# A change to a kernel

A Trainium2 kernel in Tile for eight cores. Each change is traced through the code before it is run; then its result is given, and at the end why.

## The inputs

From the reference program:

~~~python
D_MODEL = 1024
BATCH = 1
SEQ = 2048
DEPTH = 1
GRID_W = 64
CTX_LEN = 256
EPS = 1e-6
HGRN_HEADS = 4
HGRN_DK = 128
HGRN_DV = 128
HGRN_W = HGRN_HEADS * HGRN_DK
HGRN_VW = HGRN_HEADS * HGRN_DV
HGRN_CHUNK = 64
SGU_HEADS = 4
SGU_HEAD_DIM = 128
SGU_W = SGU_HEADS * SGU_HEAD_DIM
SGU_CHUNK = 128
ROWS_PER_CHUNK = SGU_CHUNK // GRID_W
MIX_W = HGRN_VW + SGU_W
IN_W = 3 * HGRN_W + 2 * HGRN_VW + 2 * SGU_W
SPLIT_POINTS = (HGRN_W, 2 * HGRN_W, 3 * HGRN_W, 3 * HGRN_W + HGRN_VW,
                3 * HGRN_W + 2 * HGRN_VW, 3 * HGRN_W + 2 * HGRN_VW + SGU_W)
N_GROUPS = 4
EXPERTS_PER_GROUP = 8
N_EXPERTS = N_GROUPS * EXPERTS_PER_GROUP
TOP_K = 2
D_EXPERT = 512
MOE_BLOCK = 128
kernel_name = 'hybrid_hgrn2_sgu_hmoe_dit'
_first_inputs = setup_float32
_narrow_inputs = setup_float32
~~~

The reference program's inputs, by name, type and shape, before any split over the cores:

~~~text
x: bfloat16 [1, 2048, 1024]
c: bfloat16 [1, 1024]
ctx: bfloat16 [1, 256, 1024]
c_ctx: bfloat16 [1024]
norm1: bfloat16 [1, 1024]
norm2: bfloat16 [1, 1024]
w_mod: bfloat16 [1, 1024, 6144]
b_mod: bfloat16 [1, 6144]
w_in: bfloat16 [1, 1024, 3584]
lb_logits: bfloat16 [1, 2, 512]
hgrn_norm: bfloat16 [1, 512]
sgu_norm: bfloat16 [1, 512]
sgu_w: bfloat16 [1, 4, 128, 128]
sgu_b: bfloat16 [1, 4, 128]
w_out: bfloat16 [1, 1024, 1024]
w_group: bfloat16 [1, 1024, 4]
b_group: bfloat16 [1, 4]
w_router: bfloat16 [1, 1024, 32]
b_router: bfloat16 [1, 32]
w_gate: bfloat16 [1, 32, 1024, 512]
w_up: bfloat16 [1, 32, 1024, 512]
w_down: bfloat16 [1, 32, 512, 1024]
final_norm: bfloat16 [1024]
~~~

## The kernel

This version passes the check below. Parts that the changes do not touch are left out, as marked.

~~~python
import numpy as np
import ml_dtypes
import concourse.bass as bass
import concourse.tile as tile
from concourse import mybir
from concourse.libnrt import PhysicalAddress, get_dma_mask_from_physical, logical_to_physical_core_id
from concourse.kernels.custom_comms.mesh import tile_mesh_allgather_device, tile_mesh_alltoall_device
BF = mybir.dt.bfloat16
F32 = mybir.dt.float32
I32 = mybir.dt.int32
U32 = mybir.dt.uint32
U16 = mybir.dt.uint16
ALU = mybir.AluOpType
ACT = mybir.ActivationFunctionType
RG = [list(range(8))]
EPS = 1e-6
CAP = 384
NB = CAP // 128
PAIR = 64
HALF = CAP // 2
LIMIT_E, LIMIT_H, LIMIT_P = CAP, HALF, PAIR
NL = 13
BLOCKS = [[(3 * e + b, 128 * b, 128) for b in range(3)] for e in range(3)] + \
    [[(9, 0, 128), (10, 128, 64), (11, HALF, 128), (12, HALF + 128, 64)]]
N_EXP = 32
ROUND128 = 1.5 * 2.0 ** 30
from concourse.dve_ops import TENSOR_MUL_SAT
ALL = ("core_a", "core_b", "hbm")
def input_shard_spec():
    return {
        "x": (None, ALL, None),
        "w_gate": (None, None, None, None),
    }
def _consts():
# ... lines 35 to 38 left out
    A = ((ch_t == ch_i) & (t <= i)).astype(np.float32) - ((ch_t == ch_i) & (t % 64 <= 31)).astype(np.float32)
    lim = np.where(ch_i < 3, 64 * (ch_i + 1) + 31, 255)
    KT = ((t > i) & (t <= lim)).astype(np.float32)
    r = [64 * m + 31 for m in range(4)]
    G = np.stack([(np.arange(n) <= r[m]) for m in range(4)], 1).astype(np.float32)
    tt = np.arange(n)
    D = np.stack([(tt > r[0]) & (tt <= r[1]), (tt > r[1]) & (tt <= r[2]), (tt > r[2]) & (tt <= r[3]),
# ... lines 46 to 53 left out
    def add(name, a):
        nonlocal off
        a = np.asarray(a, np.float32)
        assert a.shape[0] == 128
        cols[name] = (off, a.shape[1])
        off += a.shape[1]
        parts.append(a)
# ... lines 61 to 79 left out
    add("M1", same & (p[:, None] >= p[None, :]))
    add("IOTA", np.broadcast_to(p[None, :], (128, 128)))
    tr = np.arange(16)
    add("RTF", np.broadcast_to(tr[None], (128, 16)))
# ... lines 84 to 94 left out
def kernel(tc, ins, outs):
# ... lines 96 to 104 left out
    V, S, G_, T = nc.vector, nc.scalar, nc.gpsimd, nc.tensor
    H = nc.dram_tensor("h2_all", [2048, 1024], BF)
    YS = nc.dram_tensor("y_send", [1024, 1024], BF)
    with tc.sbuf_pool(name="base", bufs=1) as base, tc.psum_pool(name="psum", bufs=8) as psp, \
            tc.sbuf_pool(name="wts", bufs=12) as wp:
        def ps(dt=F32):
            return psp.tile([128, 512 if dt == F32 else 1024], dt, name="bank", tag="bank")
        def chunk(k):
            return wp.tile([128, k, 4096 // k], BF, name="wchunk", tag="wchunk")
        cb = base.tile([128, cnp.shape[1]], BF, name="cb")
        def C(name, lo=0, n=None):
            o, w = cols[name]
            return cb[:, o + lo:o + (w if n is None else lo + n)]
        tc.keep_in_program_order(S.preload_act_table_set("exp_and_others"))
        SY = mybir.DependencyInfo(mybir.DependencyClass.Sync, mybir.DependencyReason.DATA)
        chain = []
        def ld(out, in_, w=3, after=None):
            d = nc.sync.dma_start(out=out, in_=in_)
            if len(chain) >= w:
                tc.add_manual_dep(d.ins, chain[-w].ins.name, SY, reason="pace")
            if after is not None:
                tc.add_manual_dep(d.ins, after.ins.name, SY, reason="after")
            chain.append(d)
            return d
        x_sb = base.tile([128, 2, 1024], BF, name="x_sb")
        zt = base.tile([128, 256], BF, name="zt")
        G_.memset(zt[:], 0.0)
        pg = base.tile([128, 4], BF, name="pg")
        epst = base.tile([128, 1], F32, name="epst")
        V.memset(epst[:], EPS)
        malls = {nm: base.tile([128, 8, 2 * nj], F32, name="mall" + nm) for nm, nj in (("a", 2), ("b", 4))}
        rcv = base.tile([128, 8, 2, 66], BF, name="rcv")
        rcv2 = base.tile([128, 2, 8, 64], BF, name="rcv2")
        idr = base.tile([128, 8, 8], BF, name="idr")
        bvec = base.tile([128, 5, 8], BF, name="bvec")
        from contextlib import ExitStack
        late_stack = ExitStack()
        with tc.sbuf_pool(name="pa", bufs=1) as pa:
            zs = ExitStack()
            pz = zs.enter_context(tc.sbuf_pool(name="pz", bufs=1))
            rows = pa.tile([128, 128], BF, name="rows")
            rowc = pa.tile([16, 128], BF, name="rowc")
            ctx_sb = pz.tile([128, 2, 1024], BF, name="ctx_sb")
            wma = wp.tile([128, 8, 256], BF, name="wma", tag="wchunk")
            wcx = pz.tile([128, 8, 320], BF, name="wcx")
# ... lines 150 to 163 left out
            ET = mybir.EngineType
# ... lines 165 to 169 left out
            def xch(i, out_, in_, **kw):
                n = cc.remote_dma_broadcast_einops(out_, in_, remote_sem=cc.sems[i], **kw)
                cc.wait_inc(cc.sems[i], n, acquire=[out_])
# ... lines 173 to 175 left out
            def idle0(n):
                for _ in range(n):
                    T.matmul(w0[:, 0:128], C("I"), C("I"), start=True, stop=True)
            idle0(13)
            sg = pa.tile([128, 16], F32, name="sg")
            S.activation(sg[:], rC[:, 0:16], ACT.Tanh, scale=0.5)
            sil = pa.tile([128, 2, 8], BF, name="sil")
            silt = pa.tile([128, 16], F32, name="silt")
# ... lines 184 to 186 left out
            mod = pa.tile([128, 2, 48], F32, name="mod")
            def modsend(nm, w, nj):
                mps = ps()
                for j in range(nj):
                    for k in range(8):
                        T.matmul(mps[:, 2 * j:2 * j + 2], w[:, k, j * 128:(j + 1) * 128], sil[:, :, k],
                                 start=(k == 0), stop=(k == 7))
                mloc = pa.tile([128, 2 * nj], F32, name="mloc" + nm)
                V.tensor_copy(mloc[:], mps[:, 0:2 * nj])
                xch("ab".index(nm), malls[nm][:], mloc[:], repeat="R p f -> S p R f")
            def modrecv(nm, nj, b0):
                for a in range(2):
                    V.tensor_tensor(mod[:, a, b0:b0 + 8 * nj].rearrange("p (r j) -> p r j", r=8),
                                    malls[nm][:].rearrange("p r (j a) -> p a r j", a=2)[:, a],
                                    vec[:, 48 + b0:48 + b0 + 8 * nj].rearrange("p (r j) -> p r j", r=8), ALU.add)
# ... lines 202 to 206 left out
            vec = pa.tile([128, 96], F32, name="vec")
            V.tensor_copy(vec[:], rT[:, 0:96])
            h1T = pa.tile([128, 8, 256], BF, name="h1T")
            hcT = pz.tile([128, 8, 256], BF, name="hcT")
            A1 = pa.tile([128, 2, 8], F32, name="A1")
            hh = nc.sync.snap(pid // 2)
            eh = nc.sync.snap(pid % 2)
            W = {}
            def ldw(nm, src, w=3):
                W[nm] = chunk(8)
                for k in range(0, 8, 4):
                    ld(W[nm][:, k:k + 4], src[:, k:k + 4], w=w)
# ... lines 219 to 226 left out
            wsg = pa.tile([128, 4, 128], BF, name="wsg")
            bsg = pa.tile([128, 4, 128], BF, name="bsg")
            wr = base.tile([128, 8, 36], BF, name="wr")
            brow = base.tile([1, 36], BF, name="brow")
# ... lines 231 to 238 left out
            def ldw_small(nm, src):
                W[nm] = chunk(8)
                for k in range(0, 8, 4):
                    ld(W[nm][:, k:k + 4], src[:, k:k + 4])
                    if small:
                        ld(*small.pop(0), w=4)
# ... lines 245 to 251 left out
            def rms(src, ncol, tag):
                ssq = pa.tile([128, 1], F32, name="ssq" + tag)
                junk = pa.tile([128, 1024], BF, name="junk", tag="junk", bufs=1)
                S.activation(junk[:, 0:ncol], src, ACT.Square, scale=ncol ** -0.5, accum_out=ssq[:])
                r = pa.tile([128, 1], F32, name="rst" + tag)
                S.activation(r[:], ssq[:], ACT.Ln, bias=epst[:])
                S.activation(r[:], r[:], ACT.Exp, scale=-0.5)
                return r
            def norm1a(nm, src):
                xn = pz.tile([128, 2, 1024], BF, name="xn", tag="xn", bufs=1)
                for t in range(2):
                    r = rms(src[:, t], 1024, f"n1{nm}{t}")
                    V.tensor_scalar(xn[:, t], src[:, t], r[:], None, ALU.mult)
                return xn
            def norm1t(xn, fill=0):
                tps = [ps(BF) for k2 in range(2)]
                for t in range(2):
                    for k in range(8):
                        o = k % 4 * 256 + t * 128
                        T.transpose(tps[k // 4][:, o:o + 128], xn[:, t, k * 128:(k + 1) * 128], C("I"))
                    if t == 0:
                        idle0(fill)
                return tps
            def norm1b(tps, dst, a):
                for kk in range(4):
                    for k2 in range(2):
                        k = k2 * 4 + kk
                        tp = tps[k2]
                        if k2 == 0:
                            V.tensor_scalar(dst[:, k], tp[:, kk * 256:(kk + 1) * 256], A1[:, a, k:k + 1],
                                            mod[:, a, k:k + 1], ALU.mult, ALU.add)
                        else:
                            S.activation(dst[:, k], tp[:, kk * 256:(kk + 1) * 256], ACT.Identity,
                                         scale=A1[:, a, k:k + 1], bias=mod[:, a, k:k + 1])
# ... lines 286 to 290 left out
            def log_gates(zps, lf, lk, n):
                ab = pz.tile([128, 512], F32, name="ab", tag="ab", bufs=2)
                S.activation(ab[:, 0:n], zps, ACT.Abs)
                S.activation(ab[:, 0:n], ab[:, 0:n], ACT.Exp, scale=-1.0)
                S.activation(ab[:, 0:n], ab[:, 0:n], ACT.Ln, bias=1.0)
                V.scalar_tensor_tensor(lf, zps, 0.0, ab[:, 0:n], ALU.min, ALU.subtract)
                V.tensor_tensor(lk, lf, zps, ALU.subtract)
            lf = pz.tile([128, 2, 2, 512], BF, name="lf")
            lk = pz.tile([128, 2, 2, 512], BF, name="lk")
            def zmm(d, t):
                z = ps()
                for k in range(8):
                    T.matmul(z[:], h1T[:, k, t * 128:(t + 1) * 128], W["zf" if d == 0 else "zb"][:, k],
                             start=(k == 0), stop=(k == 7))
                return z
# ... lines 306 to 313 left out
            vt = pa.tile([128, 2, 512], BF, name="vt")
            vz = pz.tile([128, 2, 4, 2, 128], BF, name="vz")
            G_.memset(vz[:].rearrange("p a b c d -> p (a b c d)"), 0.0)
            for t in range(2):
                z = ps()
# ... lines 319 to 324 left out
            lfc = pz.tile([128, 2, 256], BF, name="lfc")
            lkc = pz.tile([128, 2, 256], BF, name="lkc")
            ic = pz.tile([128, 2, 64], BF, name="ic")
# ... lines 328 to 336 left out
            sgq = pa.tile([128, 2], F32, name="sgq")
            def vmm(t):
                z = ps()
                for k in range(8):
                    T.matmul(z[:], h1T[:, k, t * 128:(t + 1) * 128], W["v"][:, k], start=(k == 0), stop=(k == 7))
                V.tensor_copy(vraw[:, t], z[:])
            gp = ps()
            first = True
            for d in range(2):
                for h in range(4):
                    for t in range(2):
                        T.matmul(gp[:, (d * 4 + h) * 8:(d * 4 + h + 1) * 8], lf[:, d, t, h * 128:(h + 1) * 128],
                                 C(f"C{d}{t}"), start=first, stop=(d == 1 and h == 3 and t == 1), skip_group_check=True)
                        first = False
            gx = pa.tile([128, 2, 4, 8], F32, name="gx")
            S.activation(gx[:].rearrange("p a b c -> p (a b c)"), gp[:, 0:64], ACT.Exp)
            kt = pz.tile([128, 2, 2, 512], BF, name="kt")
# ... lines 354 to 362 left out
            ktc = pz.tile([128, 2, 256], BF, name="ktc")
# ... lines 364 to 379 left out
            st = pz.tile([128, 2, 8, 64], F32, name="st")
# ... lines 381 to 383 left out
            spt = pa.tile([128, 2, 4, 3, 128], BF, name="spt")
            snd = pz.tile([128, 8, 2, 66], BF, name="snd")
            for d in range(2):
                for h in range(4):
# ... lines 388 to 393 left out
                    if pool:
                        us = pz.tile([128, 512], F32, name="ab", tag="ab", bufs=2)
# ... lines 396 to 400 left out
                    if pool:
                        G_.tensor_copy(sv[:, 0], u(0))
                        two = lambda a: a.rearrange("p (a b) -> p a b", a=2)
                        for n in (1, 2, 3):
                            o_ = two(sv[:, n]) if n < 3 else so
                            G_.tensor_tensor(o_, two(sv[:, n - 1]), gx[:, d, h, 3 + n:4 + n].unsqueeze(2).to_broadcast([128, 2, 64]),
                                             ALU.mult)
                            G_.tensor_tensor(o_, o_, two(u(n)), ALU.add)
                        continue
                    S.copy(sv[:, 0], u(0))
# ... lines 411 to 426 left out
            bg = pa.tile([128, 1024], BF, name="bg")
            b1 = pa.tile([128, 1024], BF, name="b1")
            b2 = pa.tile([128, 1024], BF, name="b2")
            def brow_(v, dst, copy=None):
                for n in range(2):
                    bp = ps()
                    for kk in range(4):
                        T.matmul(bp[:, kk * 128:(kk + 1) * 128],
                                 bvec[:, v, n * 4 + kk:n * 4 + kk + 1].to_broadcast([128, 128]), C("I"), start=True, stop=True)
                    (copy or S.copy)(dst[:, n * 512:(n + 1) * 512], bp[:])
            qT = pa.tile([128, 4, 256], BF, name="qT")
            E = pa.tile([128, 2, 4, 2, 2, 128], BF, name="E")
            qd = pa.tile([128, 2, 4, 256], BF, name="qd")
            qc = pa.tile([128, 2, 4, 256], BF, name="qc")
            def factors(d):
                for h in range(4):
                    ep = ps()
                    hs = slice(h * 128, h * 128 + 128)
                    for t in range(2):
                        T.matmul(ep[:, t * 256:(t + 1) * 256], lf[:, d, t, hs], C(f"AA{d}"), start=(t == 0), stop=False,
                                 skip_group_check=True)
                        T.matmul(ep[:, t * 256 + 128:(t + 1) * 256], lk[:, d, t, hs], C("I"), start=False, stop=(t == 1),
                                 skip_group_check=True)
                    S.activation(E[:, d, h].rearrange("p a b c -> p (a b c)"), ep[:], ACT.Exp)
            factors(0)
            for h2_ in range(2):
# ... lines 453 to 459 left out
                if h2_ == 0:
                    brow_(0, bg)
            def scale_wo(eng, n, kk):
                eng.tensor_tensor(wo[n][:, kk:kk + 2], wo[n][:, kk:kk + 2],
                                  bg[:, n * 512:(n + 1) * 512].unsqueeze(1).to_broadcast([128, 2, 512]), ALU.mult)
            for kk in (4, 6):
                scale_wo(G_, 0, kk)
            for kk in (4, 6):
                scale_wo(G_, 1, kk)
            factors(1)
            sps = [ps() for _ in range(4)]
# ... lines 471 to 474 left out
            for sp_ in sps:
                S.copy(sp_[:].rearrange("p (a b) -> p a b", a=2), zt[:].unsqueeze(1).to_broadcast([128, 2, 256]))
            ups = []
            for h2_ in range(2):
# ... lines 479 to 485 left out
            for t in range(2):
                S.activation(gv[:, t], vraw[:, t], ACT.Gelu_apprx_tanh)
                jq = pa.tile([128, 1024], BF, name="junk", tag="junk", bufs=1)
# ... lines 489 to 496 left out
            snd2 = pz.tile([128, 8, 2, 64], BF, name="snd2")
            V.tensor_copy(snd2[:].rearrange("p r d e -> p d r e"), st[:])
            xch(3, rcv2[:], snd2[:], rearrange="R P S d e -> S P d R e")
            sc = pa.tile([128, 2, 2, 4, 128], BF, name="sc")
            for d in range(2):
                for t in range(2):
                    sp_ = sps[2 * d + t]
                    for h in range(4):
                        for a in range(4):
                            hi = (a % 2 == 1) == (d == 0)
                            c0 = (a // 2) * 64 + (a % 2) * 32 if hi else (a // 2) * 64
                            n = 32 if hi else 64
                            T.matmul(sp_[32 * a:32 * a + 32, h * 128 + c0:h * 128 + c0 + n],
                                     E[:, d, h, t, 1, 32 * a:32 * a + 32],
                                     qd[:, d, h, t * 128 + c0:t * 128 + c0 + n],
                                     start=False, stop=(h == 3 and a == 3), skip_group_check=True,
                                     tile_position=(0, 32 * a))
                    V.tensor_tensor(sc[:, d, t], sp_[:].rearrange("p (a b) -> p a b", a=4),
                                    C(f"M{d}").unsqueeze(1).to_broadcast([128, 4, 128]), ALU.mult)
            for d in range(2):
                for h in range(4):
                    G_.tensor_tensor(qc[:, d, h].rearrange("p (n i) -> p n i", n=4),
                                     qd[:, d, h].rearrange("p (n i) -> p n i", n=4),
                                     gx[:, d, h, 0:4].unsqueeze(2).to_broadcast([128, 4, 64]), ALU.mult)
            WE = []
            def load_expert(e, after=None, later=0):
                g_ = chunk(8)
                u_ = chunk(8)
                d_ = chunk(4)
                ex = nc.sync.snap(pid + 8 * e)
                todo = []
                for t_, nm in ((g_, "w_gate"), (u_, "w_up"), (d_, "w_down")):
                    kk = t_.shape[1]
                    src = ins[nm][0, bass.ds(ex, 1)].rearrange("e (k p) f -> p e k f", p=128)
                    for hf in range(2):
                        sl = slice(hf * kk // 2, (hf + 1) * kk // 2)
                        todo.append((t_[:, sl].unsqueeze(1), src[:, :, sl]))
                for i, a in enumerate(todo[:6 - later]):
                    ld(*a, w=3 if e < 2 and i + e > 1 else 2, after=after)
                WE.append((g_, u_, d_))
                return todo[6 - later:]
            load_expert(0)
            load_expert(1)
            def zero_rows(z, **kw):
                ld(YS[z * 256:(z + 1) * 256, :].rearrange("(p a) (c f) -> p (a c) f", p=128, c=4),
                   zt[:].unsqueeze(1).to_broadcast([128, 8, 256]), w=3, **kw)
            for z in range(3):
                zero_rows(z)
            held = load_expert(2, later=6)
            zs.close()
            ls = ExitStack()
            pl = ls.enter_context(tc.sbuf_pool(name="pl", bufs=1, reuse_waits="tile"))
            pr = late_stack.enter_context(tc.sbuf_pool(name="pr", bufs=1, side="right", reuse_waits="tile"))
            x2 = pr.tile([128, 2, 1024], BF, name="x2")
            bc = pr.tile([128, 2, 1024], BF, name="bc")
            h2 = pr.tile([128, 2, 1024], BF, name="h2")
            h2T = pr.tile([128, 2, 8, 128], BF, name="h2T")
            wst = pl.tile([128, 4, 128], BF, name="wst")
            tp = ps(BF)
            for h in range(4):
                T.transpose(tp[:, h * 128:(h + 1) * 128], wsg[:, h], C("I"))
            V.tensor_copy(wst[:].rearrange("p a b -> p (a b)"), tp[:, 0:512])
            sgl = pa.tile([128, 4, 256], BF, name="sgl")
            hgain = pa.tile([128, 4], F32, name="hgain")
            V.tensor_scalar(hgain[:], vec[:, 40:44], 0.5, None, ALU.mult)
            scale_wo(G_, 1, 2)
            for n, kk in ((0, 0), (0, 2), (1, 0)):
                scale_wo(V, n, kk)
            for nm in ("g",):
                for h2_ in range(2):
                    qp = ps()
                    for hh_ in range(2):
                        h = h2_ * 2 + hh_
                        for k in range(8):
                            T.matmul(qp[:, hh_ * 256:(hh_ + 1) * 256], W[nm][:, k, h * 128:(h + 1) * 128], h1T[:, k],
                                     start=(k == 0), stop=(k == 7))
                    if True:
                        th = pl.tile([128, 512], BF, name="th", tag="th", bufs=2)
                        S.activation(th[:], qp[:], ACT.Tanh, scale=0.5)
                        tg = pl.tile([128, 512], BF, name="tg", tag="tg", bufs=2)
                        V.scalar_tensor_tensor(tg[:], th[:], 1.0, qp[:], ALU.add, ALU.mult)
                        for hh_ in range(2):
                            h = h2_ * 2 + hh_
                            V.tensor_scalar(sgl[:, h], tg[:, hh_ * 256:(hh_ + 1) * 256], hgain[:, h:h + 1], None, ALU.mult)
            tc.keep_in_program_order(S.preload_act_table_set("natural_log_exp_and_others"))
            mixT = pl.tile([128, 8, 256], BF, name="mixT")
            S.activation(sgq[:], sgq[:], ACT.Ln, bias=epst[:])
            S.activation(sgq[:], sgq[:], ACT.Exp, scale=-0.5)
            for t in range(2):
# ... lines 586 to 589 left out
            for h in range(4):
# ... lines 591 to 605 left out
                o2 = pl.tile([128, 256], BF, name="o2", tag="o2", bufs=4)
# ... lines 607 to 612 left out
            lnv = pl.tile([128, 4, 256], F32, name="lno")
            rro = pl.tile([128, 4, 256], BF, name="rro")
            for h in range(4):
                T.matmul(ops[h][:, 256:512], C("ONE"), o2s[h][:], start=True, stop=True, skip_group_check=True)
                S.activation(lnv[:, h], ops[h][:, 256:512], ACT.Ln, bias=epst[:])
                S.activation(rro[:, h], lnv[:, h], ACT.Exp, scale=-0.5)
            for t in range(2):
                for h in range(4):
                    mx = pl.tile([128, 128], BF, name="mx", tag="mx", bufs=4)
                    V.scalar_tensor_tensor(mx[:], mps_[t][:, h * 128:(h + 1) * 128], vec[:, 44 + h:45 + h], bsg[:, h],
                                           ALU.mult, ALU.add)
                    G_.tensor_tensor(mixT[:, 4 + h, t * 128:(t + 1) * 128], mx[:], gu[:, h, t * 128:(t + 1) * 128], ALU.mult)
            for h in range(4):
                t1 = pl.tile([128, 256], BF, name="t1o", tag="t1o", bufs=2)
                V.tensor_tensor(t1[:], ops[h][:, 0:256], rro[:, h], ALU.mult)
                V.tensor_tensor(mixT[:, h], t1[:], sgl[:, h], ALU.mult)
            xos = [[ps() for n in range(2)] for t in range(2)]
            for t in range(2):
                for n in range(2):
                    T.matmul(xos[t][n][:], C("I"), x_sb[:, t, n * 512:(n + 1) * 512], start=True, stop=False)
                    for k in range(4, 8):
                        T.matmul(xos[t][n][:], mixT[:, k, t * 128:(t + 1) * 128], wo[n][:, k], start=False, stop=False)
            brow_(1, b1, V.tensor_copy)
            brow_(2, b2, V.tensor_copy)
            for t in range(2):
                for n in range(2):
                    for k in range(4):
                        T.matmul(xos[t][n][:], mixT[:, k, t * 128:(t + 1) * 128], wo[n][:, k], start=False, stop=(k == 3))
            rn = [pl.tile([128, 1], F32, name=f"rn2{t}") for t in range(2)]
            sq2 = [pl.tile([128, 2], F32, name=f"sq2{t}") for t in range(2)]
            hms = [[pl.tile([128, 512], F32, name=f"hm{t}{n}") for n in range(2)] for t in range(2)]
            def norm2_sq(t, n):
                jq = pa.tile([128, 1024], BF, name="junk", tag="junk", bufs=1)
                S.activation(jq[:, 0:512], xos[t][n][:], ACT.Square, scale=1 / 32, accum_out=sq2[t][:, n:n + 1])
                V.tensor_tensor(hms[t][n][:], xos[t][n][:], b1[:, n * 512:(n + 1) * 512], ALU.mult)
                if n == 0:
                    V.tensor_scalar(rn[t][:], sq2[t][:, 0:1], EPS, None, ALU.add)
            def norm2_r(t):
                S.activation(rn[t][:], sq2[t][:, 1:2], ACT.Ln, bias=rn[t][:])
                S.activation(rn[t][:], rn[t][:], ACT.Exp, scale=-0.5)
            def norm2_h(t, n):
                ns = slice(n * 512, n * 512 + 512)
                V.scalar_tensor_tensor(h2[:, t, ns], hms[t][n][:], rn[t][:], b2[:, ns], ALU.mult, ALU.add)
            norm2_sq(0, 0)
            norm2_sq(0, 1)
            norm2_r(0)
            norm2_sq(1, 0)
            norm2_h(0, 0)
            norm2_h(0, 1)
            norm2_sq(1, 1)
            norm2_r(1)
            norm2_h(1, 0)
            norm2_h(1, 1)
            ls.close()
        def gather_h(t):
            return cc.remote_dma_broadcast_einops(H[t * 1024:(t + 1) * 1024, :], h2[:, t], remote_sem=cc.sems[5],
                                                  repeat="R p f -> S (R p) f")
        hinc = gather_h(0)
        with tc.sbuf_pool(name="pb", bufs=1, reuse_waits="tile") as pb:
            iox = pb.tile([128, 128, 8], BF, name="iox")
            hix = pb.tile([128, NL, 16], BF, name="hix")
            G_.tensor_scalar(iox[:], C("IOTA").unsqueeze(2).to_broadcast([128, 128, 8]), 63.5, None, ALU.subtract)
            G_.tensor_scalar(hix[:], C("IOTA", 0, NL).unsqueeze(2).to_broadcast([128, NL, 16]), 32.0, 128.0,
                             ALU.add, ALU.mult)
            fld = pb.tile([128, 3, 16], BF, name="fld")
            G_.memset(fld[:, 1], 1.0)
            G_.tensor_scalar(fld[:, 1], fld[:, 1], C("P"), None, ALU.mult)
            G_.tensor_copy(fld[:, 0], C("RTF"))
            idl = pb.tile([128, 2, 2, 2], BF, name="idl")
            wgt = pb.tile([128, 2, 2], F32, name="wgt")
            one1 = C("ONE")[0:1, :]
            lps = []
            for t in range(2):
                tp = ps(BF)
                for k in range(8):
                    T.transpose(tp[:, k * 128:(k + 1) * 128], h2[:, t, k * 128:(k + 1) * 128], C("I"))
                (V.tensor_copy if t else S.copy)(h2T[:, t].rearrange("p a b -> p (a b)"), tp[:])
                lp = ps()
                for k in range(8):
                    T.matmul(lp[:, 0:36], h2T[:, t, k], wr[:, k], start=(k == 0), stop=False)
                T.matmul(lp[:, 0:36], one1, brow[:], start=False, stop=True)
                lps.append(lp)
            for t in range(2):
                for n in range(2):
                    S.copy(x2[:, t, n * 512:(n + 1) * 512], xos[t][n][:])
            s_ = lambda shape, dt, nm: [pb.tile(shape, dt, name=f"{nm}{t}") for t in range(2)]
            lg, gm, em = s_([128, 8], F32, "lg"), s_([128, 8], F32, "gm"), s_([128, 8], F32, "em")
            gi, ei = s_([128, 8], U32, "gi"), s_([128, 8], U32, "ei")
            gif, neg, le = s_([128, 1], F32, "gif"), s_([128, 32], F32, "neg"), s_([128, 32], F32, "le")
            d4, e4, den = s_([128, 4], F32, "d4"), s_([128, 4], F32, "e4"), s_([128, 1], F32, "den")
            dd, ed, dn2 = s_([128, 1], F32, "dd"), s_([128, 1], F32, "ed"), s_([128, 1], F32, "dn2")
            for t in range(2):
                V.memset(lg[t][:], -1e30)
            steps = [
                lambda t: V.tensor_copy(lg[t][:, 0:4], lps[t][:, 0:4]),
                lambda t: V.max(gm[t][:], lg[t][:]),
                lambda t: V.max_index(gi[t][:], gm[t][:], lg[t][:]),
                lambda t: V.tensor_copy(gif[t][:], gi[t][:, 0:1]),
                lambda t: V.tensor_scalar(neg[t][:], C("GID"), gif[t][:], -1e30, ALU.not_equal, ALU.mult),
                lambda t: V.tensor_tensor(le[t][:], neg[t][:], lps[t][:, 4:36], ALU.add),
                lambda t: V.max(em[t][:], le[t][:]),
                lambda t: V.max_index(ei[t][:], em[t][:], le[t][:]),
                lambda t: V.tensor_copy(idl[:, 0, t], ei[t][:, 0:2]),
                lambda t: V.scalar_tensor_tensor(idl[:, 1, t], gif[t][:].to_broadcast([128, 2]), -8.0, ei[t][:, 0:2],
                                                 ALU.mult, ALU.add),
            ]
            for n in range(len(steps) + 3):
                if n < len(steps):
                    steps[n](0)
                if n >= 3:
                    steps[n - 3](1)
            steps2 = [
                lambda t: V.tensor_scalar(d4[t][:], lg[t][:, 0:4], gm[t][:, 0:1], None, ALU.subtract),
                lambda t: S.activation(e4[t][:], d4[t][:], ACT.Exp, accum_out=den[t][:]),
                lambda t: V.tensor_tensor(dd[t][:], em[t][:, 1:2], em[t][:, 0:1], ALU.subtract),
                lambda t: S.activation(ed[t][:], dd[t][:], ACT.Exp),
                lambda t: V.tensor_scalar(dn2[t][:], ed[t][:], 1.0, den[t][:], ALU.add, ALU.mult),
                lambda t: V.reciprocal(wgt[:, t, 0:1], dn2[t][:]),
                lambda t: V.tensor_tensor(wgt[:, t, 1:2], wgt[:, t, 0:1], ed[t][:], ALU.mult),
            ]
            xch(4, idr[:], idl[:].rearrange("p k t j -> p (k t j)"), repeat="R p f -> S p R f")
            first = cc.last_trigger
            hinc += gather_h(1)
            zero_rows(3, after=first)
            ld(*held[0], w=2, after=first)
            cc.wait_inc(cc.sems[5], hinc, acquire=[H[:, :]])
            cst.close()
            for st_ in steps2:
                for t in range(2):
                    st_(t)
            brow_(3, bc[:, 0])
            brow_(4, bc[:, 1])
            PT = pb.tile([128, 2, 4, 128], BF, name="PT")
            wc = pb.tile([128, 2, 8], F32, name="wc")
            mo = pb.tile([128, 2, 8], BF, name="mo")
            oj = pb.tile([128, 2, 2, 8], F32, name="oj")
            idlf = pb.tile([128, 2, 2], F32, name="idlf")
            V.tensor_copy(idlf[:], idl[:, 1])
            for t in range(2):
                for j in range(2):
                    V.tensor_scalar(oj[:, j, t], C("IOTA", 0, 8), idlf[:, t, j:j + 1], None, ALU.is_equal)
                V.tensor_scalar(wc[:, t], oj[:, 0, t], wgt[:, t, 0:1], None, ALU.mult)
                V.scalar_tensor_tensor(wc[:, t], oj[:, 1, t], wgt[:, t, 1:2], wc[:, t], ALU.mult, ALU.add)
            V.tensor_tensor(mo[:], oj[:, 0], oj[:, 1], ALU.add)
            tc.keep_in_program_order(S.preload_act_table_set("silu_and_others"))
            rk, rb = ps(), ps()
            T.matmul(rk[:, 0:64], C("I"), C("GOFF"), start=True, stop=False, skip_group_check=True)
            T.matmul(rk[:, 0:64], C("I"), C("FLR"), start=False, stop=False, skip_group_check=True)
            T.matmul(rb[:, 0:16], C("I"), C("ONE", 0, 16), start=True, stop=False, skip_group_check=True)
            eq = pb.tile([128, 4, 8, 2, 2], BF, name="eq")
            idv = idr[:].rearrange("p r (k t j) -> p k t r j", t=2, k=2)
            V.tensor_tensor(eq[:].rearrange("p g r t j -> p g r (t j)"), idr[:, :, 0:4].unsqueeze(1).to_broadcast([128, 4, 8, 4]),
                            pg[:].unsqueeze(2).unsqueeze(3).to_broadcast([128, 4, 8, 4]), ALU.is_equal)
            Mg = pb.tile([128, 4, 16], BF, name="Mg")
            mflat = Mg[:].rearrange("p g r -> p (g r)")
            V.tensor_tensor(Mg[:].rearrange("p g (t r) -> p g r t", t=2), eq[:, :, :, :, 0], eq[:, :, :, :, 1], ALU.add)
            T.matmul(rk[:, 0:64], C("LMO"), mflat, start=False, stop=False, skip_group_check=True)
            cM = pb.tile([128, 64], BF, name="cM")
            V.tensor_tensor_scan(cM[:], C("RST"), mflat, 0.0, ALU.mult, ALU.add)
            lim = pb.tile([128, 64], F32, name="lim")
            V.tensor_tensor(lim[:], mflat, C("LIM"), ALU.mult)
            T.matmul(rk[:, 0:64], C("ONE"), cM[:], start=False, stop=True, skip_group_check=True)
            T.matmul(rk[:, 64:67], C("ONE"), cM[:].rearrange("p (g r) -> p g r", g=4)[:, 0:3, 15], start=True, stop=True,
                     skip_group_check=True)
            T.matmul(rk[:, 67:69], C("ONE"), cM[:, 48:64].rearrange("p (g r) -> p g r", g=2)[:, :, 7], start=True, stop=True,
                     skip_group_check=True)
            for g in range(4):
                T.matmul(rb[:, 0:16], C("LT"), Mg[:, g], start=False, stop=(g == 3), skip_group_check=True)
            po = pb.tile([128, 64], F32, name="po")
            mv = pb.tile([128, 64], F32, name="mv")
            V.tensor_tensor(mv[:], rk[:, 0:64], lim[:], ALU.is_lt)
            V.tensor_tensor(po[:], rk[:, 0:64], mv[:], ALU.mult)
            pos = pb.tile([128, 16], F32, name="pos")
            V.tensor_reduce(pos[:], po[:].rearrange("p (g r) -> p r g", g=4), mybir.AxisListType.X, ALU.add)
            lob = pb.tile([128, 2, 16], BF, name="lob")
            V.tensor_scalar(lob[:, 1], pos[:], ROUND128, ROUND128, ALU.add, ALU.subtract)
            V.tensor_copy(fld[:, 2], rb[:, 0:16])
            V.tensor_tensor(lob[:, 0], pos[:], lob[:, 1], ALU.subtract)
            oh = pb.tile([128, NL, 16], BF, name="oh")
            V.tensor_tensor(oh[:], hix[:],
                            lob[:, 1].unsqueeze(1).to_broadcast([128, NL, 16]), ALU.is_equal)
            ohh = pb.tile([128, 3, NL, 16], BF, name="ohh")
            V.tensor_tensor(ohh[:], oh[:].unsqueeze(1).to_broadcast([128, 3, NL, 16]),
                            fld[:].unsqueeze(2).to_broadcast([128, 3, NL, 16]), ALU.mult)
            ohl = pb.tile([128, 2, 128, 8], BF, name="ohl")
            for q in range(2):
                V.tensor_tensor(ohl[:, q], iox[:], lob[:, 0, q * 8:q * 8 + 8].unsqueeze(1).to_broadcast([128, 128, 8]),
                                ALU.is_equal)
            c5 = rk[:, 64:69]
            wid = pb.tile([128, 14], I32, name="wid")
            V.memset(wid[:, 13:], 1)
            V.tensor_scalar(wid[:, 0:3], c5[:, 0:3], 1.0, float(CAP), ALU.max, ALU.min)
            V.tensor_scalar(wid[:, 3:5], c5[:, 3:5], 1.0, float(HALF), ALU.max, ALU.min)
            wf = pb.tile([128, 8], F32, name="wf")
            V.tensor_scalar(wf[:, 0:5], c5, 128.0, 511.0, ALU.is_gt, ALU.mult)
            V.tensor_scalar(wf[:, 5:8], c5[:, 0:3], 256.0, 511.0, ALU.is_gt, ALU.mult)
            V.tensor_scalar(wid[:, 5:13], wf[:], 1.0, None, ALU.add)
            lst = ps()
            nl = 3 * NL
            for r in range(16):
                T.matmul(lst[:, 0:nl], ohl[:, r // 8, :, r % 8], ohh[:, :, :, r].rearrange("p a b -> p (a b)"), start=(r == 0), stop=(r == 15))
            wq = ps()
            for _ in range(9):
                T.matmul(wq[:], C("I"), cb[:, 0:512], start=True, stop=True)
            idx = pb.tile([128, 2, NL], U32, name="idx")
            lsb = pb.tile([128, 3, NL], F32, name="lsb")
            V.tensor_copy(lsb[:].rearrange("p a b -> p (a b)"), lst[:, 0:nl])
            tk = pb.tile([128, 3, NL], F32, name="tk")
            V.scalar_tensor_tensor(idx[:, 0], lsb[:, 0], 128.0, lsb[:, 1], ALU.mult, ALU.add)
            V.tensor_scalar(tk[:, 1], lsb[:, 2], 0.0, 65536.0, ALU.is_equal, ALU.mult)
            V.scalar_tensor_tensor(tk[:, 2], lsb[:, 0], float(PAIR), lsb[:, 2], ALU.mult, ALU.add)
            V.tensor_tensor(tk[:, 2], tk[:, 2], tk[:, 1], ALU.add)
            V.tensor_scalar(tk[:, 1], lsb[:, 2], float(PAIR + 1), 65536.0, ALU.is_ge, ALU.mult)
            V.scalar_tensor_tensor(idx[:, 1], tk[:, 2], 1.0, tk[:, 1], ALU.subtract, ALU.add)
            regs = {}
            for eng, et in ((T, mybir.EngineType.PE), (S, mybir.EngineType.Activation), (V, mybir.EngineType.DVE)):
                _, wv = nc.values_load_multi_w_load_instructions(
                    wid[0:1, :], engines=[et], min_val=1, max_val=512,
                    skip_runtime_bounds_check_because="clamped where they are computed")
                regs[eng] = [eng.shape_register(i) for i in range(13)]
                one = wv[13]
                if eng is T:
                    one_pe = one
                for i in range(13):
                    tc.keep_in_program_order(eng.move_shape([regs[eng][i]], [[(1, wv[i]), (one, one), (one, one), (one, one)]]))
            ms.close()
            def dyn(ap, eng, i):
                return ap.shape_from_register(regs[eng][i])
            def mul(o_, a_, b_):
                V.custom_op(TENSOR_MUL_SAT, out=o_, in0=a_, in1=b_, s0=3e38, s1=-3e38)
            es = ExitStack()
            pe = es.enter_context(tc.sbuf_pool(name="pe", bufs=1))
            xg = pe.tile([128, NL, 1024], BF, name="xg")
            for bl in BLOCKS:
                for b, _, n in bl:
                    gth = G_.indirect_dma_start(out=xg[0:n, b], out_offset=None, in_=H[:, :],
                                                in_offset=bass.IndirectOffsetOnAxis(ap=idx[0:n, 0, b:b + 1], axis=0))
                if bl is BLOCKS[0]:
                    for a in held[1:]:
                        ld(*a, w=2, after=gth)
            load_expert(3, after=gth)
            rp = ps()
            T.matmul(rp[:, 0:16], C("LT"), mo[:].rearrange("p t c -> p (t c)"), start=True, stop=True)
            rps = pb.tile([128, 16], F32, name="rps")
            V.tensor_copy(rps[:], rp[:, 0:16])
            Oh = pe.tile([128, 2, 4, 8, 16], BF, name="Oh")
            def combine_weights(part):
                for t, c in [(t, c) for t in range(2) for c in range(8)][part * 4:part * 4 + 4]:
                    V.tensor_scalar(Oh[:, t, :, c], C("IOTA", 0, PAIR).rearrange("p (a b) -> p a b", a=4),
                                    rps[:, t * 8 + c:t * 8 + c + 1], wc[:, t, c:c + 1], ALU.is_equal, ALU.mult)
            def combine_weights_t():
                tp = ps(BF)
                for t in range(2):
                    for a in range(4):
                        T.transpose(tp[:, (t * 4 + a) * 128:(t * 4 + a + 1) * 128], Oh[:, t, a].rearrange("p c b -> p (c b)"), C("I"))
                S.copy(PT[:].rearrange("p t a b -> p (t a b)"), tp[:])
            yrg = pe.tile([128, 4, 1024], BF, name="yrg")
            slr = pe.tile([128, 2, CAP], BF, name="slr")
            actp = pe.tile([128, 2, 4, 512], BF, name="actp")
            G_.memset(yrg[:].rearrange("p a b -> p (a b)"), 0.0)
            G_.memset(actp[:].rearrange("p a b c -> p (a b c)"), 0.0)
            xTs = {}
            def load_x(e):
                xT = pe.tile([128, 8, CAP], BF, name="xT", tag="xT", bufs=2)
                for i, (b, off, n) in enumerate(BLOCKS[e]):
                    tp = ps(BF)
                    for k in range(8):
                        T.transpose(tp[:, k * n:(k + 1) * n], xg[0:n, b, k * 128:(k + 1) * 128], C("I")[0:n, 0:n])
                    src = tp[:, 0:8 * n].rearrange("p (k s) -> p k s", k=8)
                    dst = xT[:, :, off:off + n]
                    (V.tensor_copy if i % 2 == (e > 0) else S.copy)(dst, src)
                xTs[e] = xT
            flag = pb.tile([1, 1], I32, name="flag")
            idle = pb.tile([1, 1], I32, name="idle")
            o32 = pe.tile([128, 32, 8, 2, 2], BF, name="o32")
            a32 = pe.tile([128, 512], BF, name="a32")
            def over_count(part):
                if part < 2:
                    V.tensor_tensor(o32[:, :, :, part], idv[:, 0, part].unsqueeze(1).to_broadcast([128, 32, 8, 2]),
                                    C("IOTA", 0, 32).unsqueeze(2).unsqueeze(3).to_broadcast([128, 32, 8, 2]), ALU.is_equal)
                else:
                    with nc.allow_low_precision("counts up to 2 are exact"):
                        V.tensor_reduce(a32[:], o32[:].rearrange("p e r t j -> p (e r t) j"), mybir.AxisListType.X, ALU.add)
            def over_flag():
                np_ = ps()
                T.matmul(np_[0:1, :], C("ONE", 0, 1), a32[:], start=True, stop=True)
                cnt = pe.tile([1, 32], F32, name="cnt")
                pair = pe.tile([1, 8, 16], F32, name="pair")
# ... lines 901 to 905 left out
                half = pe.tile([1, 8, 2], F32, name="half")
                V.tensor_reduce(half[:], np_[0:1, 384:512].rearrange("p (c r t) -> p c t r", c=8, r=8),
                                mybir.AxisListType.X, ALU.add)
                mx2 = pe.tile([1, 3], F32, name="mx2")
# ... lines 910 to 920 left out
                wk = pe.tile([1, 2, 32], F32, name="wk")
# ... lines 922 to 927 left out
                w8 = pe.tile([1, 3, 8], F32, name="w8")
                V.tensor_reduce(w8[:, 0], wk[:, 0, 0:24].rearrange("p (g c) -> p c g", g=3), mybir.AxisListType.X, ALU.add)
                V.scalar_tensor_tensor(w8[:, 0], w8[:, 0], 12.4, wk[:, 0, 24:32], ALU.max, ALU.add)
                own = pe.tile([1, 4], F32, name="own")
                V.tensor_copy(own[:, 0:1], pg[0:1, 0:1])
                V.tensor_scalar(w8[:, 1], cb[0:1, cols["IOTA"][0]:cols["IOTA"][0] + 8], own[:, 0:1], None, ALU.is_equal)
                yield
                V.tensor_tensor(w8[:, 1], w8[:, 1], w8[:, 0], ALU.mult)
# ... lines 936 to 944 left out
            def gate_up(e, f, v, off=0, n=CAP):
                wg_, wu_, _ = WE[e]
                cs = slice(off, off + n)
                gp_, up_ = ps(), ps()
                for o_, w_ in ((gp_, wg_), (up_, wu_)):
                    for k in range(8):
                        T.matmul(dyn(o_[:, 0:n], T, v), w_[:, k, f * 128:(f + 1) * 128],
                                 dyn(xTs[e][:, k, cs], T, v), start=(k == 0), stop=(k == 7))
                S.activation(dyn(slr[:, f % 2, 0:n], S, v), dyn(gp_[:, 0:n], S, v), ACT.Silu)
                ao = 256 if off else 0
                mul(dyn(actp[:, e % 2, f, ao:ao + n], V, v), dyn(up_[:, 0:n], V, v), dyn(slr[:, f % 2, 0:n], V, v))
            nys = [0]
            scat = []
            def down(e, blocks):
                for (b, off, n), reg in blocks:
                    off += 64 if off >= HALF and e == 3 else 0
                    y = yrg[:, nys[0] % 4]
                    nys[0] += 1
                    dy = (lambda ap, eng: dyn(ap, eng, reg)) if reg is not None else (lambda ap, eng: ap)
                    for c in range(2):
                        yp = ps()
# ... lines 966 to 969 left out
                        mul(dy(y[:, cs], V), dy(yp[:], V), dy(bc[:, 0, cs], V))
                    sd = G_.indirect_dma_start(out=YS[:, :], out_offset=bass.IndirectOffsetOnAxis(ap=idx[0:n, 1, b:b + 1], axis=0),
                                               in_=y[0:n], in_offset=None, bounds_check=1023, oob_is_err=False)
                    tc.declare_no_dep(sd.ins, group="scatter", reason="scattered rows are distinct")
# ... lines 974 to 978 left out
            def send_half(t):
                for n in range(2):
                    q = 2 * t + n
                    xin = YS[t * 512:(t + 1) * 512, n * 512:(n + 1) * 512].rearrange("(s a p) f -> p s a f", p=16, a=4)
                    inc = cc.remote_dma_broadcast_einops(yr[t][:, n * 4:n * 4 + 4], xin, remote_sem=cc.sems[q],
                                                         rearrange="R p S a f -> S (R p) a f")
                    sent.append(cc.last_trigger)
                    cc.wait_inc(cc.sems[q], inc, acquire=[yr[t][:, n * 4:n * 4 + 4]])
# ... lines 987 to 1022 left out
            with tc.If(fv != 0):
                with tc.sbuf_pool(name="fb", bufs=1) as fb:
                    wx = fb.tile([128, 2, 32], F32, name="wx")
                    idf = fb.tile([128, 2, 2], F32, name="idf")
                    V.tensor_copy(idf[:], idl[:, 0])
                    wj = fb.tile([128, 32], F32, name="wj")
                    for t in range(2):
                        V.tensor_scalar(wx[:, t], C("IOTA", 0, 32), idf[:, t, 0:1], wgt[:, t, 0:1], ALU.is_equal, ALU.mult)
                        V.tensor_scalar(wj[:], C("IOTA", 0, 32), idf[:, t, 1:2], wgt[:, t, 1:2], ALU.is_equal, ALU.mult)
                        V.tensor_tensor(wx[:, t], wx[:, t], wj[:], ALU.add)
                    V.memset(PT[:].rearrange("p a b c -> p (a b c)"), 0.0)
                    wcol = fb.tile([128, 2], F32, name="wcol")
                    fact = fb.tile([128, 4, 256], BF, name="fact")
                    fsl = fb.tile([128, 256], BF, name="fsl")
                    fy = fb.tile([128, 512], F32, name="fy")
                    with tc.For_i(0, N_EXP) as i:
                        for t_, nm in zip(fw, ("w_gate", "w_up", "w_down")):
                            nc.sync.dma_start(out=t_[:].unsqueeze(1),
                                              in_=ins[nm][0, bass.ds(i, 1)].rearrange("e (k p) f -> p e k f", p=128))
                        V.tensor_copy(wcol[:], wx[:, :, bass.ds(i, 1)].rearrange("p t o -> p (t o)"))
# ... lines 1043 to 1061 left out
            fin = pc.tile([128, 2, 1024], BF, name="fin")
# ... lines 1063 to 1065 left out
            tc.add_manual_dep(pre.ins, warm.ins.name, SY, reason="table")
            def idle_(n):
                for i in range(n):
                    T.matmul(wm_[:].shape_from_register(idle_reg), C("I"), bc[:, 0, 0:512].shape_from_register(idle_reg),
                             start=True, stop=True)
            fm = tc.manual_schedule(engines={ET.PE, ET.Activation, ET.DVE})
            fm.__enter__()
            for t in range(2):
                idle_(32 if t else 16)
                ssq = pb.tile([128, 2], F32, name=f"fs{t}")
                jk = pc.tile([128, 512], BF, name="jk", tag="jk", bufs=1)
                sc = pc.tile([128, 1024], BF, name="sc", tag="sc", bufs=1)
                rr = pb.tile([128, 1], F32, name=f"fr{t}")
# ... lines 1079 to 1119 left out
~~~

## The check

Each version is built for the chip and then run in the instruction-level simulator with its race detector on. The run must end, and the outputs must be finite and agree with the reference within bounds. A version can fail by a data race, a semaphore race, a deadlock, NaN or inf, wrong values, a read of memory that it has not written, or a refusal by the build. The simulator fills memory that was never written with NaN and refuses most reads of bytes that still belong to an earlier tile. Tile gives a tile its slot at its first write; tiles of one tag take their slots in the order in which the code first writes them, while other ready work may be reordered; a deadlock over slots is found when the kernel is built.

## Change 1, to the kernel above

~~~diff
--- before.py
+++ after.py
@@ -540,7 +540,7 @@
             def zero_rows(z, **kw):
                 ld(YS[z * 256:(z + 1) * 256, :].rearrange("(p a) (c f) -> p (a c) f", p=128, c=4),
                    zt[:].unsqueeze(1).to_broadcast([128, 8, 256]), w=3, **kw)
-            for z in range(3):
+            for z in range(2):
                 zero_rows(z)
             held = load_expert(2, later=6)
             zs.close()
@@ -656,8 +656,8 @@
             norm2_sq(0, 0)
             norm2_sq(0, 1)
             norm2_r(0)
+            norm2_h(0, 0)
             norm2_sq(1, 0)
-            norm2_h(0, 0)
             norm2_h(0, 1)
             norm2_sq(1, 1)
             norm2_r(1)
@@ -733,11 +733,12 @@
             xch(4, idr[:], idl[:].rearrange("p k t j -> p (k t j)"), repeat="R p f -> S p R f")
             first = cc.last_trigger
             hinc += gather_h(1)
+            zero_rows(2, after=first)
             zero_rows(3, after=first)
             ld(*held[0], w=2, after=first)
             cc.wait_inc(cc.sems[5], hinc, acquire=[H[:, :]])
             cst.close()
-            for st_ in steps2:
+            for st_ in steps2[:4]:
                 for t in range(2):
                     st_(t)
             brow_(3, bc[:, 0])
@@ -747,13 +748,6 @@
             mo = pb.tile([128, 2, 8], BF, name="mo")
             oj = pb.tile([128, 2, 2, 8], F32, name="oj")
             idlf = pb.tile([128, 2, 2], F32, name="idlf")
-            V.tensor_copy(idlf[:], idl[:, 1])
-            for t in range(2):
-                for j in range(2):
-                    V.tensor_scalar(oj[:, j, t], C("IOTA", 0, 8), idlf[:, t, j:j + 1], None, ALU.is_equal)
-                V.tensor_scalar(wc[:, t], oj[:, 0, t], wgt[:, t, 0:1], None, ALU.mult)
-                V.scalar_tensor_tensor(wc[:, t], oj[:, 1, t], wgt[:, t, 1:2], wc[:, t], ALU.mult, ALU.add)
-            V.tensor_tensor(mo[:], oj[:, 0], oj[:, 1], ALU.add)
             tc.keep_in_program_order(S.preload_act_table_set("silu_and_others"))
             rk, rb = ps(), ps()
             T.matmul(rk[:, 0:64], C("I"), C("GOFF"), start=True, stop=False, skip_group_check=True)
@@ -795,9 +789,10 @@
             V.tensor_tensor(ohh[:], oh[:].unsqueeze(1).to_broadcast([128, 3, NL, 16]),
                             fld[:].unsqueeze(2).to_broadcast([128, 3, NL, 16]), ALU.mult)
             ohl = pb.tile([128, 2, 128, 8], BF, name="ohl")
-            for q in range(2):
-                V.tensor_tensor(ohl[:, q], iox[:], lob[:, 0, q * 8:q * 8 + 8].unsqueeze(1).to_broadcast([128, 128, 8]),
-                                ALU.is_equal)
+            for eng, r0, r1 in ((G_, 13, 16), (V, 0, 8), (V, 8, 13)):
+                n = r1 - r0
+                eng.tensor_tensor(ohl[:, r0 // 8, :, r0 % 8:r0 % 8 + n], iox[:, :, 0:n],
+                                  lob[:, 0, r0:r1].unsqueeze(1).to_broadcast([128, 128, n]), ALU.is_equal)
             c5 = rk[:, 64:69]
             wid = pb.tile([128, 14], I32, name="wid")
             V.memset(wid[:, 13:], 1)
@@ -816,14 +811,24 @@
                 T.matmul(wq[:], C("I"), cb[:, 0:512], start=True, stop=True)
             idx = pb.tile([128, 2, NL], U32, name="idx")
             lsb = pb.tile([128, 3, NL], F32, name="lsb")
+            V.scalar_tensor_tensor(idx[:, 0], lst[:, 0:NL], 128.0, lst[:, NL:2 * NL], ALU.mult, ALU.add)
             V.tensor_copy(lsb[:].rearrange("p a b -> p (a b)"), lst[:, 0:nl])
             tk = pb.tile([128, 3, NL], F32, name="tk")
-            V.scalar_tensor_tensor(idx[:, 0], lsb[:, 0], 128.0, lsb[:, 1], ALU.mult, ALU.add)
             V.tensor_scalar(tk[:, 1], lsb[:, 2], 0.0, 65536.0, ALU.is_equal, ALU.mult)
             V.scalar_tensor_tensor(tk[:, 2], lsb[:, 0], float(PAIR), lsb[:, 2], ALU.mult, ALU.add)
             V.tensor_tensor(tk[:, 2], tk[:, 2], tk[:, 1], ALU.add)
             V.tensor_scalar(tk[:, 1], lsb[:, 2], float(PAIR + 1), 65536.0, ALU.is_ge, ALU.mult)
             V.scalar_tensor_tensor(idx[:, 1], tk[:, 2], 1.0, tk[:, 1], ALU.subtract, ALU.add)
+            for st_ in steps2[4:]:
+                for t in range(2):
+                    st_(t)
+            V.tensor_copy(idlf[:], idl[:, 1])
+            for t in range(2):
+                for j in range(2):
+                    V.tensor_scalar(oj[:, j, t], C("IOTA", 0, 8), idlf[:, t, j:j + 1], None, ALU.is_equal)
+                V.tensor_scalar(wc[:, t], oj[:, 0, t], wgt[:, t, 0:1], None, ALU.mult)
+                V.scalar_tensor_tensor(wc[:, t], oj[:, 1, t], wgt[:, t, 1:2], wc[:, t], ALU.mult, ALU.add)
+            V.tensor_tensor(mo[:], oj[:, 0], oj[:, 1], ALU.add)
             regs = {}
             for eng, et in ((T, mybir.EngineType.PE), (S, mybir.EngineType.Activation), (V, mybir.EngineType.DVE)):
                 _, wv = nc.values_load_multi_w_load_instructions(
~~~

### Trace

1. Hunks, in order.
 - zero_rows: the loop shrinks from z = 0..2 to 0..1. Touches `YS`, `zt`, `chain`.
 - norm2: `norm2_h(0, 0)` moves before `norm2_sq(1, 0)`. Touches `h2[:,0,0:512]`, `hms[0][0]`, `rn[0]`, `b2`.
 - After `gather_h(1)`: `zero_rows(2, after=first)` is added, writing `YS` rows 512..767.
 - `steps2` is cut to its first four entries at the old place.
 - The `idlf`, `oj`, `wc`, `mo` block is removed there.
 - `ohl`: two Vector instructions become one on GpSimd (r 13..15) and two on Vector (r 0..7 and 8..12).
 - `idx[:, 0]` is computed from `lst` (PSUM) before the `lsb` copy, instead of from `lsb`.
 - `steps2[4:]` and the removed block reappear after `idx[:, 1]`, before the register loads.

2. Zeroing. Is each 256-row block of `YS` still zeroed once? z = 0, 1 come early, and 2, 3 follow with `after=first`: rows 0..255, 256..511, 512..767, 768..1023. All 1024 rows are covered. The source `zt` is in `base` and lives to the end. Scatters into `YS` come from `down`, traced much later in the code. The scatters overlap those rows as a traced DRAM tensor, so the write-after-write edge is Tile's, as it is for z = 3. `declare_no_dep(..., group="scatter")` is applied to the scatter instructions; the zeroing DMAs go through `ld`, which puts none in that group.

3. Can the new `ld` close a cycle? Its waits are on `chain[-3]` and on `first`. `held = load_expert(2, later=6)` issues nothing, so the three entries before it are z = 1, z = 0 and a load of expert 1 (or loads in left-out lines). All were issued earlier and none needs a later instruction. `first` is the trigger of `xch(4)`, traced before it. `zero_rows(3)` and `ld(*held[0])` then wait on slightly different earlier entries. The waits point backwards only, so there is no cycle here.

4. norm2 order. `norm2_h(0, 0)` reads `hms[0][0]` (written by `norm2_sq(0, 0)`), `rn[0]` (written by `norm2_r(0)`) and `b2` (written by `brow_(2, ...)`). All three come before it. `norm2_sq(1, 0)` runs its Square on Scalar and its multiply on Vector, which now sits behind `norm2_h(0, 0)`. That one waits for Scalar's `norm2_r(0)`, already ahead of the Square on Scalar. No wait points back. Values do not change.

5. `steps2[:4]` are d4, e4 with `den`, dd, ed, for t = 0 and 1. Both Exp activations remain ahead of `preload_act_table_set("silu_and_others")`, so no Exp crosses the table switch in program order. The rest are dn2, reciprocal and multiply, all on Vector. They read `ed`, `den` and `wgt`, which are `pb` tiles with one name per t, so nothing reuses their slots. `cst.close()` and `ms.close()` close stacks whose contents are left out; the moved block now stands between them, still before `ms.close()` as it was.

6. Moved block: who reads `wc`, `mo`, `wgt`, `oj` in the gap? The gap holds the `rk`/`rb` matmuls, `eq`, `Mg`, `cM`, `lob`, `oh`, `ohh`, `ohl`, `wid`, `lst`, `idx`. None names them. First readers: `T.matmul(rp[:, 0:16], C("LT"), mo...)` for `mo`, `combine_weights` for `wc`, and the fallback for `wgt`; all are later. Inside the block, `oj` is written for every j and t before `mo` is added, and `wgt[:, t, 0:1]` and `1:2` are written by `steps2[5]` and `[6]` just above. Closed.

7. `ohl` by hand. Trip (G_, 13, 16): n = 3, output `ohl[:, 1, :, 5:8]`, input `lob[:, 0, 13:16]`. Trip (V, 0, 8): `ohl[:, 0, :, 0:8]`, `lob[:, 0, 0:8]`. Trip (V, 8, 13): `ohl[:, 1, :, 0:5]`, `lob[:, 0, 8:13]`. Together r = 0..15, each once. `iox[:, :, 0:n]` is valid if its last axis repeats, and it does: `C("IOTA").unsqueeze(2).to_broadcast([128, 128, 8])`. Shapes are [128, 128, n] throughout. The matmul reads `ohl[:, r // 8, :, r % 8]`, which fits.

8. Is the GpSimd instruction legal? Its operands are `ohl`, `iox`, `lob`, all SBUF, so its lack of PSUM access does not bite. `iox` was written by GpSimd too, partition by partition, and the cores keep their own partitions; the Trainium skill's GPSIMD page warns only about reads of partitions another core wrote. `lob` comes from Vector and `ohl` goes to TensorE, with Tile's semaphores for both. The Trainium skill does not say that `is_equal` is barred there. Loop names `eng` and `n` are rebound by later loops or used as function parameters; no later closure reads them stale.

9. `idx[:, 0]`. The new line is `V.scalar_tensor_tensor(idx[:, 0], lst[:, 0:NL], 128.0, lst[:, NL:2 * NL], ALU.mult, ALU.add)`. Written first: `lst = ps()`, filled by sixteen matmuls ending at `stop=(r == 15)`, columns 0..38, so columns 0..12 and 13..25 are both written. No unwritten read and no missing order. Values would be the same, since `lsb` was a plain fp32 copy of these columns.

10. Are the operands allowed? `ps()` takes its tile from `psp`, a `psum_pool`. So in0 = `lst[:, 0:13]` and in1 = `lst[:, 13:26]` are both tensor streams from PSUM. The Trainium skill's PSUM page states that a VectorE instruction may take at most one tensor input from PSUM, and that with two the chip reads the second as zeros and reports no error. The exceptions, pointer scalars and the match-value pairs, do not cover this: 128.0 is an immediate and in1 is a [128, 13] tensor. The old line read `lsb`, SBUF, for both.

11. What would that do where nothing refuses it? in1 becomes 0, so idx = 128 × field 0. Field 1 of `fld` is `C("P")`, by its name the partition within a token tile. Every token of a tile would then collapse onto row 128 × tile in `in_=H[:, :]`. With that column lost, the experts gather wrong rows of `H`, finite and in bounds: wrong values.

12. Other two-input Vector reads in the change: `norm2_h(0, 0)`, `steps2[4:]` and the `idlf`/`oj`/`wc`/`mo` block are all SBUF, and `ohl` too. Elsewhere in print, each Vector two-tensor instruction pairs a PSUM tile with an SBUF one (`lps` with `neg`, `qp` with `th`, `yp` with `bc`).

13. Weighing. Zeroing, norm2, the split of `steps2`, the moved block and `ohl` all close. One fault remains, certain on every schedule: two PSUM tensor inputs in one Vector instruction. It is visible statically in the operands, so an operand check in the build would meet it before anything runs; failing such a check, the zeros in in1 give wrong gather rows. Whether the builder has the check is not shown. The forecast is a refusal by the build over the operand rule, with wrong values the nearest alternative.

Verdict before the run: the build refuses it (chance of passing: 13 in 100).

### Result

The version was refused by the build.

~~~text
AssertionError: tensor_tensor on nc.gpsimd: is_equal with in0 dt.bfloat16, in1 dt.bfloat16 and out dt.bfloat16 has no Pool-engine datapath: with a floating-point out the Pool engine runs only pow, or add, subtract and mult on floating-point inputs (neuron-cc: NCC_IBIR766 "the Pool engine only supports pow/add/subtract/mult for float TensorTensor", or NCC_IXCG966 / NCC_IXCG083 when in0 is a 32- or 64-bit integer); use nc.vector.tensor_tensor
~~~

## Trying a fix

The message refuses a `tensor_tensor` on `nc.gpsimd`: `is_equal` with in0, in1 and out in bfloat16, where Pool runs only pow, add, subtract and mult. Change 1's tuple `(G_, 13, 16)` brings it about: `iox`, `lob` and `ohl` are all BF tiles. Step 8 let it through. A repair can put those three columns on an engine whose `tensor_tensor` compares; `V` ran them before, and the three column ranges can stay. The other printed `G_.tensor_tensor` calls use mult or add. A second fault is the one of step 10: `idx[:, 0]` takes both tensor inputs from `lst` in PSUM, where the Trainium skill's PSUM page allows one. Copying columns `NL:2 * NL` into `lsb[:, 1]` first leaves one PSUM input and keeps `idx[:, 0]` ahead of the full copy.

~~~diff
--- before.py
+++ after.py
@@ -790,5 +790,5 @@
                             fld[:].unsqueeze(2).to_broadcast([128, 3, NL, 16]), ALU.mult)
             ohl = pb.tile([128, 2, 128, 8], BF, name="ohl")
-            for eng, r0, r1 in ((G_, 13, 16), (V, 0, 8), (V, 8, 13)):
+            for eng, r0, r1 in ((V, 13, 16), (V, 0, 8), (V, 8, 13)):
                 n = r1 - r0
                 eng.tensor_tensor(ohl[:, r0 // 8, :, r0 % 8:r0 % 8 + n], iox[:, :, 0:n],
@@ -812,5 +812,6 @@
             idx = pb.tile([128, 2, NL], U32, name="idx")
             lsb = pb.tile([128, 3, NL], F32, name="lsb")
-            V.scalar_tensor_tensor(idx[:, 0], lst[:, 0:NL], 128.0, lst[:, NL:2 * NL], ALU.mult, ALU.add)
+            V.tensor_copy(lsb[:, 1], lst[:, NL:2 * NL])
+            V.scalar_tensor_tensor(idx[:, 0], lst[:, 0:NL], 128.0, lsb[:, 1], ALU.mult, ALU.add)
             V.tensor_copy(lsb[:].rearrange("p a b -> p (a b)"), lst[:, 0:nl])
             tk = pb.tile([128, 3, NL], F32, name="tk")
~~~

All sixteen columns of `ohl` now come from Vector, each once, and `idx[:, 0]` has one PSUM and one SBUF input. The early copy adds 13 fp32 values per partition in a tile that exists, and the full copy rewrites them with the same numbers, so values hold and no space is added. What remains is a fault hidden behind the refusal, in the moved blocks or the later zeroing; both traced clean, so passing is likely. Chance of passing: 86 in 100.

The patched version passed the check.

The run confirms that the patched version builds and passes the check; it was not run on a chip. The patch cures the Pool comparison rather than quieting the check. It gives up the change's move of columns 13 to 15 of `ohl` to GpSimd, and keeps the three-part split and the early `idx[:, 0]`. No run tested the `idx[:, 0]` hunk alone, so its need rests on the PSUM page.

## Why change 1 failed

The rule comes from the message: with a floating-point out, the Pool engine runs `tensor_tensor` only for pow, or for add, subtract and mult on floating-point inputs. Before the change each `ohl` comparison was issued on `V`, which protected these lines. The message names this comparison and says nothing of the `idx[:, 0]` line, which stands later in the code.

On a chip. The build refuses this version, so no program exists and nothing reaches a chip.

The trace in hindsight. The outcome was forecast rightly by a wrong cause: the forecast rested on step 10's two PSUM inputs, while the refusal came from the Pool comparison.

Step 8 held the deciding instruction and took the absence of a known bar on `is_equal` as leave to run it. Its memory and partition points are beside the rule that decided.

Step 7's slices are right, but no step found a rule that lets the Pool engine run this operation on these types. Step 13's "One fault remains" leaves this one out, and its claim that `ohl` closes is false for the same reason.

Three smaller claims are also wrong, and none of them bears on the refusal. Step 3 says that `zero_rows(3)` and `ld(*held[0])` wait on slightly different earlier entries. In the printed loads the order z = 0, 1, 2 is unchanged, so they still wait on z = 0 and z = 2. Step 5's "one name per t" does not hold for `wgt`, which is one tile for both t. Step 12's "each Vector two-tensor instruction pairs a PSUM tile with an SBUF one" is too wide: `V.tensor_tensor(lim[:], mflat, C("LIM"), ALU.mult)` reads two SBUF tiles.

Step 10's reading of `lst` as two PSUM tensor inputs agrees with the PSUM page; whether the builder refuses that was not run. The patched version does not have it: it reads `lst[:, 0:NL]` from PSUM and `lsb[:, 1]` from SBUF.

To carry over. When a change moves an elementwise instruction to GpSimd, check its ALU operation with the operand and output types, not only its memory: as the message puts it, with a floating-point out the Pool engine runs a `tensor_tensor` only for pow, or for add, subtract and mult on floating-point inputs.
